# A change to a kernel

A Trainium2 kernel in raw Bass for eight cores. Each change is traced through the code before it is run; then its result is given, and at the end why.

## The inputs

From the reference program:

~~~python
D_MODEL = 1024
BATCH = 8
SEQ = 4096
DEPTH = 1
HEAD_DIM = 64
MIX_WIDTH = D_MODEL
ATT_WIDTH = MIX_WIDTH // 2
CONV_WIDTH = MIX_WIDTH - ATT_WIDTH
N_ATT_HEADS = ATT_WIDTH // HEAD_DIM
N_CONV_GROUPS = CONV_WIDTH // HEAD_DIM
N_GROUPS = N_ATT_HEADS + N_CONV_GROUPS
CONV_K = 3
D_FF = 256 * ((8 * D_MODEL // 3 + 255) // 256)
Q_BLOCK = 128
N_MOD = 9
EPS = 1e-6
IN_COLS = 3 * ATT_WIDTH + N_ATT_HEADS + 3 * CONV_WIDTH
def setup_inputs(seed: int = 0) -> dict:
    key = jax.random.key(seed)
    ks = jax.random.split(key, 20)
    f32 = jnp.float32
    D = D_MODEL
    def nrm(k, shape, fan_in):
        return jax.random.normal(k, shape, f32) * (fan_in ** -0.5)
    def gain(k, n):
        return 1.0 + 0.02 * jax.random.normal(k, (n,), f32)
    return {
        "x": jax.random.normal(ks[0], (BATCH, SEQ, D), f32),
        "c": jax.random.normal(ks[1], (BATCH, D), f32),
        "ada_w": nrm(ks[2], (D, N_MOD * D), D),
        "ada_b": 0.02 * jax.random.normal(ks[3], (N_MOD * D,), f32),
        "norm1_g": gain(ks[4], D),
        "ffn1_w_gate": nrm(ks[5], (D, D_FF), D),
        "ffn1_w_up": nrm(ks[6], (D, D_FF), D),
        "ffn1_w_down": nrm(ks[7], (D_FF, D), D_FF),
        "norm2_g": gain(ks[8], D),
        "w_in": nrm(ks[9], (D, IN_COLS), D),
        "forget_bias": 3.0 + 3.0 * jax.random.uniform(ks[10], (N_ATT_HEADS,), f32),
        "conv_w": nrm(ks[11], (CONV_K, CONV_WIDTH), CONV_K),
        "group_norm_g": gain(ks[12], MIX_WIDTH),
        "w_out": nrm(ks[13], (MIX_WIDTH, D), MIX_WIDTH),
        "norm3_g": gain(ks[14], D),
        "ffn2_w_gate": nrm(ks[15], (D, D_FF), D),
        "ffn2_w_up": nrm(ks[16], (D, D_FF), D),
        "ffn2_w_down": nrm(ks[17], (D_FF, D), D_FF),
        "final_g": gain(ks[18], D),
    }
~~~

## The kernel

This version passes the check below. Parts that the changes do not touch are left out, as marked.

~~~python
from contextlib import ExitStack
import numpy as np
import concourse.bass as bass
import concourse.mybir as mybir
from concourse.bass_utils import run_bass_kernel_spmd
F32 = mybir.dt.float32
BF16 = mybir.dt.bfloat16
AF = mybir.ActivationFunctionType
ALU = mybir.AluOpType
NB = 8
TB = 512
NFC = 22
EPS = 1e-6
NEG = -30000.0
FH = ((0, 12), (12, 10))
NSLOT = 5
NSLOT1 = 8
TAIL = 60
REST = 70
N_CONST = 19
IN_UNITS = [(0, 256), (256, 256), (512, 256), (768, 256), (1024, 256), (1280, 264),
            (1544, 256), (1800, 256), (2056, 256), (2312, 256), (2568, 256), (2824, 256)]
IN_ORDER = (4, 5, 0, 1, 2, 3, 8, 10, 6, 9, 11, 7)
class Eng:
    def __init__(self, e):
        self.e = e
        self.seen = {}
    def wait_ge(self, sem, n):
        if n > self.seen.get(id(sem), 0):
            self.e.wait_ge(sem, n)
            self.seen[id(sem)] = n
class Banks:
    def __init__(self, banks):
        self.banks = banks
        self.turn = {}
        self.until = {}
        self.bank = {}
        self.end = {}
    def next(self, ring):
        k = self.turn.get(ring, 0)
        self.turn[ring] = k + 1
        return ring[k % len(ring)]
    def take(self, name, b, sem, n):
        self.bank[name] = b
        before = self.until.get(b)
        self.until[b] = (sem, n)
        return before
    def close(self, name):
        self.end[name] = len(self.end) + 1
    def tile(self, name):
        return self.banks[self.bank[name]]
WIDE = (0, 1, 2, 3, 4, 5, 6, 7)
FRING = (6, 7)
EARLY = 4
FRING4 = (2, 6, 3, 7)
def build_program():
    nc = bass.Bass("TRN2", target_bir_lowering=False)
    def din(name, shape):
        return nc.dram_tensor(name, shape, F32, kind="ExternalInput")
# ... lines 60 to 72 left out
    out_d = nc.dram_tensor("outc", [NB, 128, 8 * TB], F32, kind="ExternalOutput")
    def dscr(name, shape, dt=BF16):
        return nc.dram_tensor(name, shape, dt, kind="Internal")
# ... lines 76 to 82 left out
    hm_d = dscr("hms", [NB, 128, 8 * TB])
    with ExitStack() as st:
        base = [nc.sbuf_base + (-nc.sbuf_base) % 64]
        def at(name, off, shape, dt):
            return nc.alloc_sbuf_tensor_at(name, shape, dt, offset=off)
        def room(nbytes):
            off = base[0]
            base[0] += nbytes + (-nbytes) % 32
            return off
        def sem(name):
            return st.enter_context(nc.semaphore(name))
# ... lines 94 to 96 left out
        KT = at("KT", o_arena, [128, 4, 8 * TB], BF16)
# ... lines 98 to 119 left out
        sl = [at(f"sl{k}", o_pt + 3072 + 1024 * k, [128, TB], BF16) for k in range(3)]
        csb = at("csb", o_pt, [128, TB], F32)
        y1 = [at(f"y1{k}", o_pt + 2048 + 2048 * k, [128, TB], F32) for k in range(2)]
        o_osb = room(4096)
        osb = [at(f"osb{k}", o_osb + 2048 * k, [128, TB], F32) for k in range(2)]
        o_sq = room(4096)
        sq = [at(f"sq{k}", (o_sq if k < 4 else o_osb) + 1024 * (k % 4), [128, TB], BF16) for k in range(8)]
        nt = [at(f"nt{k}", room(2048), [128, TB], F32) for k in range(2)]
        osq = [at(f"osq{k}", o_sq + 1024 * k, [128, TB], BF16) for k in range(2)]
        o_gsrc = room(8192)
        gsrc = [at(f"gsrc{k}", o_gsrc + 2048 * k, [128, TB], F32) for k in range(4)]
        ada_late = [at(f"ada_late{k}", o_gsrc + 4096 * k, [128, 1024], F32) for k in range(2)]
        rs = [at(f"rs{k}", room(2048), [128, TB], F32) for k in range(2)]
# ... lines 133 to 159 left out
        pbanks = [st.enter_context(nc.psum_tensor(f"pb{k}", [128, 512], F32)) for k in range(8)]
# ... lines 161 to 167 left out
        d_ada = [sem(f"d_ada{k}") for k in range(5)]
        d_adl = [sem(f"d_adl{k}") for k in range(2)]
        d_adg = [sem(f"d_adg{k}") for k in range(2)]
        d_x = [sem(f"d_x{k}") for k in range(2)]
        d_x1s = [sem(f"d_x1s{k}") for k in range(2)]
        d_x1l = [sem(f"d_x1l{k}") for k in range(2)]
        d_hms = [sem(f"d_hms{k}") for k in range(8)]
        d_hm7 = sem("d_hm7")
        d_hml = sem("d_hml")
        d_out = [sem(f"d_out{k}") for k in range(2)]
        pe_done = sem("pe_done")
        p_const, p_ones = sem("p_const"), sem("p_ones")
        a_scol, a_sq, a_ln, a_rs = sem("a_scol"), sem("a_sq"), sem("a_ln"), sem("a_rs")
        a_h1, a_h2, a_h3 = sem("a_h1"), sem("a_h2"), sem("a_h3")
        a_silu, a_th, a_csb, a_bsb, a_y1 = sem("a_silu"), sem("a_th"), sem("a_csb"), sem("a_bsb"), sem("a_y1")
        a_gsq, a_gln, a_grs, a_q, a_v = sem("a_gsq"), sem("a_gln"), sem("a_grs"), sem("a_q"), sem("a_v")
        a_gcs, a_gcl, a_gcr = sem("a_gcs"), sem("a_gcl"), sem("a_gcr")
# ... lines 185 to 189 left out
        v_yT, v_k, v_z, v_v, v_cum, v_g = sem("v_yT"), sem("v_k"), sem("v_z"), sem("v_v"), sem("v_cum"), sem("v_g")
        v_bias, v_po, v_out, v_f = sem("v_bias"), sem("v_po"), sem("v_out"), sem("v_f")
        G = Banks(pbanks)
# ... lines 193 to 198 left out
        def nkb_of(i):
            return 4 * i + 4
        def pair_steps(i):
            return [(pr, kb) for pr in range(4) for kb in range(nkb_of(i))]
        def step0(i):
            return sum(4 * nkb_of(j) for j in range(i))
        def norms_in_order():
            order = [("n1", 0), ("n1", 1), ("n1", 2)]
            for i in range(2, NB):
                order += [("n2", i - 1), ("n1", i + 1)]
            order.append(("n2", NB - 1))
            for i in range(1, NB):
                order.append(("n3", i - 1))
                if i < NB - 1:
                    order.append(("nf", i - 1))
            order += [("n3", NB - 1), ("nf", NB - 2), ("nf", NB - 1)]
            return order
        def ada_at(i, t):
            if i == 0:
                return range(32 + 16 * min(t, 11) // 11, 32 + 16 * min(t + 1, 11) // 11)
            if i == 1:
                return range(48 + 32 * t // NFC, 48 + 32 * (t + 1) // NFC)
            t += NFC * (i - 3)
            return range(80 + 64 * max(0, t) // 88, min(144, 80 + 64 * max(0, t + 1) // 88))
        def later(i, t, n):
            return (i + (t + n) // NFC, (t + n) % NFC)
        HALF_AT = {}
        LOAD_AT = {}
        for i_ in range(NB):
            for t_ in range(NFC):
                for k_ in ada_at(i_, t_):
                    if k_ % 8 == 7:
                        HALF_AT[later(i_, t_, 2 if i_ > 0 else 1)] = k_ // 8
                    if k_ % 2 == 1 and 24 <= k_ // 2 + 2 < 72:
                        LOAD_AT.setdefault(later(i_, t_, 1), []).append(k_ // 2 + 2)
        NORMS = norms_in_order()
        sq_before = {}
        for m, name in enumerate(NORMS):
            norm_no[name] = m
            sq_before[name] = 8 * m
        def tensor_program(e):
            pe = Eng(e)
            def open_group(name, sem, n, bank=None):
                before = G.take(name, G.next(WIDE) if bank is None else bank, sem, n)
                if before is not None:
                    pe.wait_ge(before[0], before[1])
                return G.tile(name)
            def close_group(mm, name):
                mm.then_inc(pe_done, 1)
                G.close(name)
            def unit(name):
                if name not in unit_no:
                    n = unit_no[name] = len(unit_no)
                    pe.wait_ge(d_ws[n % NSLOT], 16 * (n // NSLOT + 1))
                return wsl[unit_no[name] % NSLOT]
            def unit_used(name, group):
                unit_end[unit_no[name]] = G.end[group]
            def mod_half(n):
                v, hc = n // 2, n % 2
                pe.wait_ge(v_ada, 8 * n + 8)
                ps = open_group(("mod", v, hc), v_modc, n + 1)
                for f in range(4):
                    mm = e.matmul(ps[:, f:f + 1], mod_acc[n % 2][:, f * 128:(f + 1) * 128], ones_f[:, 0:1],
                                  start=True, stop=True)
                close_group(mm, ("mod", v, hc))
            def norm_stats(kind, i):
                m = norm_no[(kind, i)]
                ps = open_group((kind, i), a_ln, m + 1)
                for dc in range(8):
                    pe.wait_ge(a_sq, sq_before[(kind, i)] + dc + 1)
                    mm = e.matmul(ps[:], mean_b[:], sq[dc][:], start=(dc == 0), stop=(dc == 7))
                close_group(mm, (kind, i))
            def ffn1(i):
                for h, (f0, nf) in enumerate(FH):
                    for fc in range(f0, f0 + nf):
                        n = NFC * i + fc
                        for kind, W, sem in (("g1", W1g, a_silu), ("u1", W1u, v_act)):
                            if i == 0 and fc % 2 == 0:
                                pe.wait_ge(d_w1[fc + (kind == "u1")], 16)
                            ps = open_group((kind, i, fc), sem, n + 1)
                            for kc in range(8):
                                pe.wait_ge(a_h1, 8 * i + kc + 1)
                                mm = e.matmul(ps[:], W[:, fc, kc, :], hT[:, kc, :], start=(kc == 0), stop=(kc == 7))
                            close_group(mm, (kind, i, fc))
# ... lines 283 to 288 left out
                    for dc in range(8):
                        m = 16 * i + 8 * h + dc
                        ps = open_group(("d1", i, h, dc), v_dn1, m + 1)
                        if i == 0:
                            pe.wait_ge(d_wc1[dc], 16 * (h + 1))
                        else:
                            pe.wait_ge(d_ws1[dc], 16 * (2 * i + h - 1))
                        dv = wd1[m % NSLOT1][:, 0:nf * 128].rearrange("p (j d) -> p j d", j=nf)
                        for j in range(nf):
                            pe.wait_ge(v_act, NFC * i + f0 + j + 1)
                            mm = e.matmul(ps[:], dv[:, j, :], actT[:, j, :], start=(j == 0), stop=(j == nf - 1))
                        close_group(mm, ("d1", i, h, dc))
            def gn_conv(i, n):
                pe.wait_ge(a_gcs, 4 * i + n + 1)
                ps = open_group(("gc", i, n), a_gcl, 4 * i + n + 1, n % 2 if i <= EARLY else 2 * (n % 2))
                mm = e.matmul(ps[:], blk_b[:], sq[n % 2][:], start=True, stop=True)
                close_group(mm, ("gc", i, n))
            tile_no = [0]
            def in_proj(i):
                if i > 0:
                    pe.wait_ge(d_hml, 16 * i)
                v0v = unit(("in", i, 4))[:, 0:2048].rearrange("p (k f) -> p k f", k=8)
                v1v = unit(("in", i, 5))[:, 0:2112].rearrange("p (k f) -> p k f", k=8)
                for tt in range(4):
                    n = 4 * i + tt
                    for what, wv, nw, sem in (("v0", v0v, 256, a_v), ("v1", v1v, 264, v_v)):
                        ps = open_group((what, i, tt), sem, n + 1)
                        for kc in range(8):
                            if i == 0:
                                pe.wait_ge(a_h1, 8 * NB + kc + 1)
                            mm = e.matmul(ps[:, 0:nw], hT[:, kc, tt * 128:(tt + 1) * 128], wv[:, kc, :],
                                          start=(kc == 0), stop=(kc == 7))
# ... lines 321 to 323 left out
                for u in range(4):
# ... lines 325 to 339 left out
                    if u == 2:
                        pe.wait_ge(v_z, 3 * i + 3)
                        ps = open_group(("cum", i), v_cum, 2 * i + 2)
                        e.matmul(ps[:, 0:32], tri_f[:], sp_[:].rearrange("p a h -> p (a h)"), start=True, stop=True)
# ... lines 344 to 346 left out
                for cc in range(4):
                    for what, u0, sem in (("C", 8, a_csb), ("X", 10, v_u), ("B", 6, a_bsb)):
# ... lines 349 to 355 left out
                        unit_used(wname, (what, i, cc))
            def ffn2(i, rings):
                for h, (f0, nf) in enumerate(FH):
                    for j in range(nf):
                        fc = f0 + j
                        n = NFC * i + fc
                        for kind, sem in (("g2", v_sg), ("u2", v_act2)):
                            wname = (kind, i, fc // 2)
                            wv = unit(wname)[:, 0:2048].rearrange("p (k f) -> p k f", k=8)
                            ps = open_group((kind, i, fc), sem, n + 1, G.next(rings[-1]))
                            for kc in range(8):
                                pe.wait_ge(a_h3, 8 * i + kc + 1)
                                mm = e.matmul(ps[:], wv[:, kc, (fc % 2) * 128:(fc % 2 + 1) * 128], hF[:, kc, :],
                                              start=(kc == 0), stop=(kc == 7))
                                if kc == 7:
                                    close_group(mm, (kind, i, fc))
                                    unit_used(wname, (kind, i, fc))
                                yield (kind, i, fc) if kc == 7 else None
                    for dc in range(8):
                        wname = ("d2", i, h, dc)
                        dv = unit(wname)[:, 0:nf * 128].rearrange("p (j d) -> p j d", j=nf)
                        ps = open_group(("d2", i, h, dc), v_dn2, 16 * i + 8 * h + dc + 1, G.next(rings[-1]))
                        for j in range(nf):
                            pe.wait_ge(v_act2, NFC * i + f0 + j + 1)
                            mm = e.matmul(ps[:], dv[:, j, :], actT[:, j, :], start=(j == 0), stop=(j == nf - 1))
                            if j == nf - 1:
                                close_group(mm, ("d2", i, h, dc))
                                unit_used(wname, ("d2", i, h, dc))
                            yield ("d2", i, h, dc) if j == nf - 1 else None
            def attention(i):
                steps = pair_steps(i)
                nkb = nkb_of(i)
                rings = [FRING4 if i <= EARLY else FRING]
                fgen = ffn2(i - 1, rings) if i > 0 else iter(())
                done = [0]
                def fill(upto, key):
                    while done[0] < upto:
                        name = next(fgen)
                        done[0] += 1
                        if name is not None:
                            closed.setdefault(key, []).append(name)
                def qk(s):
                    pr, kb = steps[s]
                    dq = kb - 4 * i
                    n0 = max(0, dq) * 128
                    pe.wait_ge(a_q, 4 * i + pr + 1)
                    pe.wait_ge(v_k, 4 * (kb // 4) + pr + 1)
                    t = tile_no[0] % 2 if i > EARLY else 0
                    tile_no[0] += 1
                    both = []
                    for half in range(2):
                        ps = open_group(("s", i, s, half), a_p, 2 * (step0(i) + s) + half + 1, 2 * t + half)
                        both.append(ps)
                    for half in range(2):
                        b0 = 64 * half
                        mm = e.matmul(both[half][:, n0:TB], KT[b0:b0 + 64, pr, kb * 128:(kb + 1) * 128],
                                      qT[b0:b0 + 64, pr, n0:TB], start=True, stop=(dq < 0))
                        if dq < 0:
                            close_group(mm, ("s", i, s, half))
                    if dq >= 0:
                        for half in range(2):
                            mm = e.matmul(both[half][:, n0:n0 + 128], ident_b[:], mask_b[:], start=False, stop=True)
                            close_group(mm, ("s", i, s, half))
                def pv(s):
                    pr, kb = steps[s]
                    n0 = max(0, kb - 4 * i) * 128
                    for half in range(2):
                        k = 2 * (step0(i) + s) + half
                        if kb == 0:
                            open_group(("po", i, pr, half), v_po, 8 * i + 2 * pr + half + 1, 4 + half)
                        po = G.tile(("po", i, pr, half))
                        pe.wait_ge(a_v, 4 * i + 4)
                        pe.wait_ge(v_v, 4 * i + 4)
                        pe.wait_ge(p_ones, 1)
                        pe.wait_ge(a_p, k + 1)
                        c0 = 2 * half
                        mm = e.matmul(po[:, n0:TB], Vc[:, kb, pr, c0:c0 + 128], pt[(2 * s + half) % 6][:, n0:TB],
                                      start=(kb == 0), stop=(kb == nkb - 1))
                        if kb == nkb - 1:
                            close_group(mm, ("po", i, pr, half))
                def gn_att(pr):
                    pe.wait_ge(a_gsq, 8 * i + 2 * pr + 2)
                    t = tile_no[0] % 2 if i > EARLY else 0
                    tile_no[0] += 1
                    ps = open_group(("ga", i, pr), a_gln, 4 * i + pr + 1, 2 * t)
                    e.matmul(ps[:], wa_b[0:65, :], osq[0][0:65, :], start=True, stop=False)
                    mm = e.matmul(ps[:], wb_b[:], osq[1][:], start=False, stop=True)
                    close_group(mm, ("ga", i, pr))
                total = 528 - TAIL if i > 0 else 0
                if i == NB - 1:
                    total = 528 - TAIL - REST
                qk(0)
                for s in range(len(steps)):
                    if s + 1 < len(steps) and i > EARLY:
                        qk(s + 1)
                    fill(total * (2 * s + 1) // (2 * len(steps)), (i, s))
                    if s + 1 < len(steps) and i <= EARLY:
                        qk(s + 1)
                    pv(s)
                    fill(total * (2 * s + 2) // (2 * len(steps)), (i, s))
                    if s >= nkb and s % nkb == 2:
                        gn_att(s // nkb - 1)
                    if s == 3 or (s == 5 and i > 0):
# ... lines 459 to 466 left out
                gn_att(3)
                if i > 0:
                    fill(total + TAIL, (i, last))
                rings.append(WIDE)
                return fgen
            def out_proj(i):
                for dc in range(8):
                    wname = ("o", i, dc // 2)
                    wv = unit(wname)[:, 0:2048].rearrange("p (k f) -> p k f", k=8)
                    ps = open_group(("out", i, dc), v_out, 8 * i + dc + 1)
                    for n_, kc in enumerate((4, 5, 6, 7, 0, 1, 2, 3)):
                        pe.wait_ge(v_yT, 12 * i + (kc - 3 if kc >= 4 else 4 + 2 * kc + 2))
                        mm = e.matmul(ps[:], wv[:, kc, (dc % 2) * 128:(dc % 2 + 1) * 128], yT[:, kc, :],
                                      start=(n_ == 0), stop=(n_ == 7))
                    close_group(mm, ("out", i, dc))
                    unit_used(wname, ("out", i, dc))
                    if dc == 2 and 0 < i < NB - 1:
                        norm_stats("nf", i - 1)
            pe.wait_ge(p_const, N_CONST)
            norm_stats("n1", 0)
            for n in range(4):
                mod_half(n)
# ... lines 489 to 505 left out
        def scalar_program(e):
            act = Eng(e)
            def group(name):
                act.wait_ge(pe_done, G.end[name])
                return G.tile(name)
            def square(kind, i, dc):
                name = (kind, i)
                if kind == "n1":
                    act.wait_ge(d_x[i % 2], 16 * (i // 2 + 1))
                    if i >= 3:
                        act.wait_ge(d_hms[dc], 16 * (i - 2))
                elif kind == "n2":
                    act.wait_ge(v_dn1, 16 * i + 8 + dc + 1)
                elif kind == "n3":
                    act.wait_ge(pe_done, G.end[("ga", i, 3)])
                    act.wait_ge(v_out, 8 * i + dc + 1)
                else:
                    act.wait_ge(pe_done, G.end[("ga", min(i + 1, NB - 1), 3)])
                    act.wait_ge(v_yT, 12 * min(i + 2, NB))
                    act.wait_ge(v_dn2, 16 * i + 8 + dc + 1)
                m = norm_no[name]
                if m > 0:
                    act.wait_ge(pe_done, G.end[NORMS[m - 1]])
                e.activation(sq[dc][:], xb[i % 2][:, dc, :], AF.Square).then_inc(a_sq, 1)
            def rstd(kind, i):
                m = norm_no[(kind, i)]
# ... lines 532 to 546 left out
            def h1(i):
                if i > 0:
                    act.wait_ge(pe_done, G.end[("u1", i - 1, NFC - 1)])
                for dc in range(8):
                    act.wait_ge(v_nm1, 8 * i + dc + 1)
                    c0 = dc if i < NB else 24 + dc
                    e.activation(hT[:, dc, :], nt[dc % 2][:], AF.Identity, bias=modc[:, c0:c0 + 1],
                                 scale=1.0).then_inc(a_h1, 1)
            def h2(i, dc):
                n = 8 * (i - 1) + dc
                act.wait_ge(v_nm2, n + 1)
                if i < NB - 1:
                    dst = sq[dc][:]
                else:
                    dst = h7[:, dc, :]
                e.activation(dst, nt[dc % 2][:], AF.Identity, bias=modc[:, 24 + dc:25 + dc],
                             scale=1.0).then_inc(a_h2, 1)
            def store_h2(i, dc):
                n = 8 * (i - 1) + dc
                act.wait_ge(a_h2, n + 1)
                e.dma_start(out=hm_d[i][:, dc * TB:(dc + 1) * TB], in_=sq[dc][:]).then_inc(d_hms[dc], 16)
            def h3(i, dc):
                act.wait_ge(v_nm3, 8 * i + dc + 1)
                if i == 0 and dc == 0:
                    act.wait_ge(d_hm7, 16)
                e.activation(hF[:, dc, :], nt[dc % 2][:], AF.Identity, bias=modc[:, 48 + dc:49 + dc],
                             scale=1.0).then_inc(a_h3, 1)
            def load_rows(i, t):
                for p in LOAD_AT.get((i, t), ()):
                    act.wait_ge(v_ada, 2 * p - 2)
                    e.dma_start(out=ada_late[p % 2][:], in_=ada_d[p // 8, p // 4 % 2, p % 4]).then_inc(d_adg[p % 2], 16)
            def ffn1(i):
                for fc in range(NFC):
# ... lines 580 to 586 left out
                        square("n2", i - 1, 2 * fc - 1)
                    if i > 1 and fc == 6:
                        rstd("n2", i - 1)
                    if i > 1 and 7 <= fc <= 10:
                        h2(i - 1, 2 * fc - 14)
                        h2(i - 1, 2 * fc - 13)
                    if i > 1 and 8 <= fc <= 11:
                        store_h2(i - 1, 2 * fc - 16)
                        store_h2(i - 1, 2 * fc - 15)
                    if 16 <= fc <= 19:
                        square("n1", i + 1, 2 * fc - 32)
                        square("n1", i + 1, 2 * fc - 31)
                rstd("n1", i + 1)
                h1(i + 1)
            gcr = [nt[0], nt[1], rs[0], rs[1]]
            def gc_square(i, n):
                act.wait_ge(v_cv, 4 * i + n + 1)
                if n >= 2:
                    act.wait_ge(pe_done, G.end[("gc", i, n - 2)])
                e.activation(sq[n % 2][:], gsrc[n][:], AF.Square).then_inc(a_gcs, 1)
            def gc_rstd(i, n0):
                if i == 0:
                    act.wait_ge(v_nm1, 8 * NB + 8)
# ... lines 610 to 613 left out
                for n in range(n0, n0 + 2):
                    ps = group(("gc", i, n))
                    e.activation(gcr[n][:], ps[:], AF.Ln, bias=EPS, scale=1.0).then_inc(a_gcl, 1)
                for n in range(n0, n0 + 2):
                    act.wait_ge(a_gcl, 4 * i + n + 1)
                    e.activation(gcr[n][:], gcr[n][:], AF.Exp, scale=-0.5).then_inc(a_gcr, 1)
            def gn_ln(i, pr):
                k = 4 * i + pr
                ps = group(("ga", i, pr))
                act.wait_ge(v_yT, 12 * i + (4 + 2 * pr if pr > 0 else 0))
                e.activation(gnr[:], ps[:], AF.Ln, bias=0.0, scale=1.0).then_inc(a_gln, 1)
                act.wait_ge(a_gln, k + 1)
                e.activation(gnr[:], gnr[:], AF.Exp, scale=-0.5).then_inc(a_grs, 1)
            def in_proj(i):
                kind, j = ("n2", NB - 1) if i == 0 else ("n3", i - 1)
                def norm_h(dc):
                    if i == 0:
                        h2(j, dc)
                    else:
                        h3(j, dc)
# ... lines 634 to 653 left out
                for cc in range(4):
# ... lines 655 to 662 left out
                    ps = group(("B", i, cc))
                    act.wait_ge(v_yT, 12 * i)
                    e.copy(gsrc[cc][:], ps[:]).then_inc(a_bsb, 1)
                    act.wait_ge(v_u, m + 1)
                    e.activation(y1[cc % 2][:], ubuf[cc % 2][:, 2:TB + 2], AF.Identity,
                                 scale=vecs[:, 48 + cc:49 + cc]).then_inc(a_y1, 1)
            def tanh(name):
                _, i, fc = name
                n = NFC * i + fc
                ps = group(name)
                act.wait_ge(v_sg, n - 1)
                e.activation(th[n % 2][:], ps[:], AF.Tanh, scale=0.5).then_inc(a_th, 1)
            def tanhs(key):
                for name in closed.get(key, ()):
                    if name[0] == "g2":
                        tanh(name)
            def ga_square(i, pr):
                act.wait_ge(v_po, 8 * i + 2 * pr + 2)
                if pr > 0:
                    act.wait_ge(pe_done, G.end[("ga", i, pr - 1)])
                else:
                    act.wait_ge(pe_done, G.end[("gc", i, 3)])
                e.activation(osq[0][0:65, :], osb[0][0:65, :], AF.Square).then_inc(a_gsq, 1)
                e.activation(osq[1][:], osb[1][:], AF.Square).then_inc(a_gsq, 1)
            def attention(i):
                steps = pair_steps(i)
                nkb = nkb_of(i)
                act.wait_ge(v_bias, i + 1)
                for s, (pr, kb) in enumerate(steps):
                    n0 = max(0, kb - 4 * i) * 128
                    if s == 0:
                        act.wait_ge(v_u, 4 * i + 4)
                    elif s <= 2:
                        act.wait_ge(v_cv, 4 * i + 2 + s)
                    for half in range(2):
                        k = 2 * (step0(i) + s) + half
                        h = 2 * pr + half
                        ps = group(("s", i, s, half))
                        e.activation(pt[(2 * s + half) % 6][:, n0:TB], ps[:, n0:TB], AF.Exp, bias=biasT[:, kb, h:h + 1],
                                     scale=0.125).then_inc(a_p, 1)
                    if s == 2:
                        gc_square(i, 0)
                        gc_square(i, 1)
                    if s == 4:
                        gc_rstd(i, 0)
                        gc_square(i, 2)
                        gc_square(i, 3)
                    if s == (4 if i == 0 else 6):
                        gc_rstd(i, 2)
                    if s >= nkb and s % nkb == 1:
                        ga_square(i, s // nkb - 1)
                    if s >= nkb and s % nkb == 3:
                        gn_ln(i, s // nkb - 1)
                    if s > 0:
                        tanhs((i, s - 1))
                tanhs((i, len(steps) - 1))
                ga_square(i, 3)
                tanhs((i, len(steps)))
                gn_ln(i, 3)
            def out_proj(i):
                if 0 < i < NB - 1:
                    for dc in range(8):
                        square("nf", i - 1, dc)
                    rstd("nf", i - 1)
                for dc in range(8):
                    square("n3", i, dc)
# ... lines 729 to 754 left out
        def vector_program(e):
            dve = Eng(e)
            def group(name):
                dve.wait_ge(pe_done, G.end[name])
                return G.tile(name)
# ... lines 760 to 799 left out
            def mod_derive(l):
                e.scalar_tensor_tensor(acol[:, l * 8:(l + 1) * 8], modc[:, (3 * l + 1) * 8:(3 * l + 2) * 8], 1.0,
                                       vecs[:, l * 8:(l + 1) * 8], ALU.add, ALU.mult).then_inc(v_mods, 1)
            def mod_gate(l):
                e.tensor_scalar(gcol[:, l * 8:(l + 1) * 8], modc[:, (3 * l + 2) * 8:(3 * l + 3) * 8],
                                (0.5, 1.0, 0.25)[l], None, ALU.mult).then_inc(v_mods, 1)
# ... lines 806 to 818 left out
            def nt_free(kind, i):
                if kind == "n1":
                    dve.wait_ge(a_h1, 8 * i + 8)
                elif kind == "n2":
                    dve.wait_ge(a_h2, 8 * i)
                else:
                    dve.wait_ge(a_h3, 8 * i + 8)
            def ada_hook(i, t):
                for k in ada_at(i, t):
                    ada_row(k)
                if (i, t) in HALF_AT:
                    mod_half(HALF_AT[(i, t)])
# ... lines 831 to 863 left out
            def gc_scale(i, n):
                dve.wait_ge(a_gcr, 4 * i + n + 1)
                e.scalar_tensor_tensor(yT[:, 4 + n, :], gsrc[n][:], vecs[:, 36 + n:37 + n], gcr[n][:],
                                       ALU.mult, ALU.mult).then_inc(v_yT, 1)
            def final_scale(i, dc):
                dve.wait_ge(a_rs, norm_no[("nf", i)] + 1)
                e.scalar_tensor_tensor(xb[i % 2][:, dc, :], xb[i % 2][:, dc, :], vecs[:, 24 + dc:25 + dc],
                                       rs[1][:], ALU.mult, ALU.mult).then_inc(v_fx, 1)
# ... lines 872 to 945 left out
            def ffn2_part(key):
                for name in closed.get(key, ()):
                    i = name[1]
                    ps = group(name)
                    if name[0] == "g2":
                        n = NFC * i + name[2]
                        dve.wait_ge(a_th, n + 1)
                        e.scalar_tensor_tensor(sg2[n % 2][:], th[n % 2][:], 1.0, ps[:],
                                               ALU.add, ALU.mult).then_inc(v_sg, 1)
                    elif name[0] == "u2":
                        n = NFC * i + name[2]
                        f0 = 0 if name[2] < 12 else 12
                        dve.wait_ge(v_sg, n + 1)
                        if name[2] == 12:
                            dve.wait_ge(pe_done, G.end[("d2", i, 0, 7)])
                        e.tensor_tensor(actT[:, name[2] - f0, :], ps[:], sg2[n % 2][:],
                                        ALU.mult).then_inc(v_act2, 1)
                    else:
                        _, i, h, dc = name
                        dve.wait_ge(v_mods, 6)
                        if h == 1:
                            dve.wait_ge(v_dn2, 16 * i + dc + 1)
                        e.scalar_tensor_tensor(xb[i % 2][:, dc, :], ps[:], gcol[:, 16 + dc:17 + dc],
                                               xb[i % 2][:, dc, :], ALU.mult, ALU.add).then_inc(v_dn2, 1)
            def po_copy(i, pr):
                if pr > 0:
                    dve.wait_ge(a_gsq, 8 * i + 2 * pr)
                    dve.wait_ge(v_yT, 12 * i + 4 + 2 * pr)
                dve.wait_ge(a_f, i + 1)
                for half, np_ in ((0, 65), (1, 128)):
                    h = 2 * pr + half
                    ps = group(("po", i, pr, half))
                    e.tensor_tensor(osb[half][0:np_, :].rearrange("p (a t) -> p a t", a=4),
                                    ps[0:np_, :].rearrange("p (a t) -> p a t", a=4),
                                    fsc[0:np_, :, h][:, :, None].broadcast_to([np_, 4, 128]),
                                    ALU.mult).then_inc(v_po, 1)
            def ga_scale(i, pr):
                dve.wait_ge(a_grs, 4 * i + pr + 1)
                dve.wait_ge(v_po, 8 * i + 2 * pr + 2)
                for half in range(2):
                    b0 = 64 * half
                    e.scalar_tensor_tensor(yT[b0:b0 + 64, pr, :], osb[half][b0:b0 + 64, :],
                                           vecs[b0:b0 + 64, 32 + pr:33 + pr], gnr[b0:b0 + 64, :],
                                           ALU.mult, ALU.mult).then_inc(v_yT, 1)
            def attention(i):
                steps = pair_steps(i)
                nkb = nkb_of(i)
                for s in range(len(steps)):
                    if s >= nkb and s % nkb == 0:
                        po_copy(i, s // nkb - 1)
                    ffn2_part((i, s))
                    if s == 4 or (s == 6 and i > 0):
                        gc_scale(i, s - 4)
                        gc_scale(i, s - 3)
                        if i == 0:
                            gc_scale(i, 2)
                            gc_scale(i, 3)
                    if s >= nkb and s % nkb == 3:
                        ga_scale(i, s // nkb - 1)
                po_copy(i, 3)
                ffn2_part((i, len(steps)))
                ga_scale(i, 3)
            def out_proj(i):
                dve.wait_ge(v_mods, 4)
                if i > 0:
                    dve.wait_ge(d_x1l[i % 2], 16 * ((i + 1) // 2))
                for dc in range(8):
                    ps = group(("out", i, dc))
                    e.scalar_tensor_tensor(xb[i % 2][:, dc, :], ps[:], gcol[:, 8 + dc:9 + dc],
                                           xb[i % 2][:, dc, :], ALU.mult, ALU.add).then_inc(v_out, 1)
                    if 0 < i < NB - 1 and dc >= 4:
                        final_scale(i - 1, 2 * dc - 8)
                        final_scale(i - 1, 2 * dc - 7)
# ... lines 1019 to 1037 left out
            nt_free("n3", NB - 2)
            dve.wait_ge(v_yT, 12 * NB)
            for dc in range(8):
                nm("n3", NB - 1, dc)
# ... lines 1042 to 1052 left out
            def converted(source):
                c = conv_no[source]
                sp.wait_ge(d_conv[c % 8], 16 * (c // 8 + 1))
            def load_d1(i, h):
                nf = FH[h][1]
                for dc in range(8):
                    m = 16 * i + 8 * h + dc
                    sp.wait_ge(pe_done, G.end[("d1", (m - 8) // 16, (m - 8) // 8 % 2, dc)])
                    sp.wait_ge(d_s1s[dc], 16 * (h + 1))
                    e.dma_start(out=wd1[dc][:, 0:nf * 128],
                                in_=s1d[h * 8 + dc][:, 0:nf * 128]).then_inc(d_ws1[dc], 16)
            def keep_d1(h):
                nf = FH[h][1]
                for dc in range(8):
                    sp.wait_ge(d_wc1[dc], 16 * (h + 1))
                    e.dma_start(out=s1d[h * 8 + dc][:, 0:nf * 128],
                                in_=wd1[dc][:, 0:nf * 128]).then_inc(d_s1s[dc], 16)
            def load(name, src, ncol, source):
                n = unit_no[name]
                if n >= NSLOT:
                    sp.wait_ge(pe_done, unit_end[n - NSLOT])
                elif n < 4:
                    sp.wait_ge(pe_done, G.end[("d1", NB - 1, 1, min(4, (4224 * (n + 1) - 1) // 3072))])
                else:
                    sp.wait_ge(v_modc, 18)
                converted(source)
                e.dma_start(out=wsl[n % NSLOT][:, 0:ncol], in_=src).then_inc(d_ws[n % NSLOT], 16)
            def load_ada(v):
                for p in range(8 * v, 8 * v + 8):
                    if v < 2:
                        if p >= 5:
                            sp.wait_ge(v_ada, 2 * p - 8)
                        e.dma_start(out=ada_early[p % 5][:], in_=ada_d[v, p // 4 % 2, p % 4]).then_inc(d_ada[p % 5], 16)
                    else:
                        sp.wait_ge(v_ada, max(32, 2 * p - 2))
                        e.dma_start(out=ada_late[p % 2][:], in_=ada_d[v, p // 4 % 2, p % 4]).then_inc(d_adl[p % 2], 16)
            def load_x(i):
                if i >= 2:
                    sp.wait_ge(d_x1s[i % 2], 16 * (i // 2))
                if i >= 3:
                    sp.wait_ge(v_nm2, 8 * (i - 2))
                src = x_d[i] if i < NB else x1_d[0]
                e.dma_start(out=xb[i % 2][:].rearrange("p a t -> p (a t)"), in_=src).then_inc(d_x[i % 2], 16)
            def store_x1(i):
                sp.wait_ge(v_dn1, 16 * i + 16)
                e.dma_start(out=x1_d[i], in_=xb[i % 2][:].rearrange("p a t -> p (a t)")).then_inc(d_x1s[i % 2], 16)
# ... lines 1099 to 1128 left out
        def gpsimd_program(e):
            gp = Eng(e)
            count = [0]
            def const(op):
                op.then_inc(p_const, 1)
                count[0] += 1
                gp.wait_ge(p_const, count[0])
            def load_w1(u):
                src = w1g_d if u % 2 == 0 else w1u_d
                W = W1g if u % 2 == 0 else W1u
                k = u // 2
                e.dma_start(out=W[:, 2 * k:2 * k + 2, :, :].rearrange("p a k f -> p (a k f)"),
                            in_=src[k]).then_inc(d_w1[u], 16)
# ... lines 1142 to 1165 left out
            def cast_d1(h):
                nf = FH[h][1]
                for dc in range(8):
                    if h == 1:
                        gp.wait_ge(pe_done, G.end[("d1", 0, 0, dc)])
                        gp.wait_ge(d_s1s[dc], 16)
                    elif dc >= 5:
                        gp.wait_ge(v_ada, 32)
                    e.dma_start(out=wd1[dc][:, 0:nf * 128],
                                in_=w1d_d[h * 8 + dc][:, 0:nf * 128]).then_inc(d_wc1[dc], 16)
            def conv(name, out_ap, in_ap):
                c = conv_no[name] = len(conv_no)
                if c >= 8:
                    gp.wait_ge(d_conv[c % 8], 16 * (c // 8))
                e.dma_start(out=out_ap, in_=in_ap).then_inc(d_conv[c % 8], 16)
            todo = [(("in", u), sin[u][:, 0:8 * IN_UNITS[u][1]], win_d[u][:, 0:8 * IN_UNITS[u][1]]) for u in IN_ORDER]
            todo += [(("o", u), sout[u], wout_d[u]) for u in range(4)]
            for h, (f0, nf) in enumerate(FH):
                for u in range(f0 // 2, (f0 + nf) // 2):
                    todo += [(("g2", u), s2g[u], w2g_d[u]), (("u2", u), s2u[u], w2u_d[u])]
                for k in range(8 * h, 8 * h + 8):
                    todo.append((("d2", k), s2d[k][:, 0:nf * 128], w2d_d[k][:, 0:nf * 128]))
            gp.wait_ge(v_ada, 28)
            for u in range(12):
                load_w1(u)
            cast_d1(0)
            for u in range(12, 22):
                load_w1(u)
            cast_d1(1)
            for c, (name, out_ap, in_ap) in enumerate(todo):
                t = 2 * NFC + 128 * c // len(todo)
                gp.wait_ge(pe_done, G.end[("u1", t // NFC, t % NFC)])
                conv(name, out_ap, in_ap)
            gp.wait_ge(pe_done, G.end[("u1", NB - 1, NFC - 1)])
            e.memset(Vc[:, :, :, 64:66], 1.0).then_inc(p_ones, 1)
            def load_h(i):
                gp.wait_ge(pe_done, G.end[("B", i - 1, 3)])
                if i < NB - 1:
                    for dc in range(8):
                        gp.wait_ge(d_hms[dc], 16 * i)
                else:
                    gp.wait_ge(d_hm7, 16)
                e.dma_start(out=hT[:].rearrange("p a t -> p (a t)"), in_=hm_d[i]).then_inc(d_hml, 16)
            def load_x1(i):
                if i == 1:
                    gp.wait_ge(d_x1s[1], 16 * (NB // 2))
                    gp.wait_ge(v_nm2, 8 * (NB - 1))
                else:
                    gp.wait_ge(d_out[i % 2], 16 * (i // 2))
                e.dma_start(out=xb[i % 2][:].rearrange("p a t -> p (a t)"), in_=x1_d[i]).then_inc(d_x1l[i % 2], 16)
            def store_out(i):
                gp.wait_ge(v_fx, 8 * i + 8)
                e.dma_start(out=out_d[i], in_=xb[i % 2][:].rearrange("p a t -> p (a t)")).then_inc(d_out[i % 2], 16)
            gp.wait_ge(a_h2, 8 * (NB - 1))
            e.dma_start(out=hm_d[NB - 1], in_=h7[:].rearrange("p a t -> p (a t)")).then_inc(d_hm7, 16)
            load_x1(1)
            for i in range(NB):
# ... lines 1223 to 1228 left out
            for dc in range(8):
                gp.wait_ge(v_fx, 8 * (NB - 1) + dc + 1)
                e.dma_start(out=out_d[NB - 1][:, dc * TB:(dc + 1) * TB], in_=xb[(NB - 1) % 2][:, dc, :]).then_inc(d_out[1], 16)
            gp.wait_ge(d_out[0], 16 * (NB // 2))
            gp.wait_ge(d_out[1], 16 * (NB // 2 - 1 + 8))
        with nc.Block() as block:
            block.tensor(tensor_program)
# ... lines 1236 to 1240 left out
_CACHE = {}
def _col(v):
    return np.ascontiguousarray(np.asarray(v, np.float32).reshape(-1, 128).T)
def _units(w, first, ncol):
    return w[:, first:first + ncol].reshape(8, 128, ncol).transpose(1, 0, 2).reshape(128, 8 * ncol)
def _ffn_resident(w):
    return np.ascontiguousarray(w.reshape(8, 128, 11, 2, 128).transpose(2, 1, 3, 0, 4).reshape(11, 128, 2048))
def _down(w):
    out = np.zeros((16, 128, 1536), np.float32)
    for h, (f0, nf) in enumerate(FH):
        for dc in range(8):
            t = w[f0 * 128:(f0 + nf) * 128, dc * 128:(dc + 1) * 128].reshape(nf, 128, 128)
            out[h * 8 + dc, :, 0:nf * 128] = t.transpose(1, 0, 2).reshape(128, nf * 128)
    return out
# ... lines 1255 to 1296 left out
~~~

## The check

Each version is built for the chip and then run in the instruction-level simulator with its race detector on. The run must end, and the outputs must be finite and agree with the reference within bounds. A version can fail by a data race, a semaphore race, a deadlock, NaN or inf, wrong values, a read of memory that it has not written, or a refusal by the build. The simulator fills memory that was never written with NaN and refuses most reads of bytes that still belong to an earlier tile.

## Change 1, to the kernel above

~~~diff
--- before.py
+++ after.py
@@ -231,6 +231,9 @@
                         HALF_AT[later(i_, t_, 2 if i_ > 0 else 1)] = k_ // 8
                     if k_ % 2 == 1 and 24 <= k_ // 2 + 2 < 72:
                         LOAD_AT.setdefault(later(i_, t_, 1), []).append(k_ // 2 + 2)
+        KORDER = (4, 5, 6, 7, 0, 1, 2, 3)
+        YT_AT = [6, 8, 10, 12, 1, 2, 3, 4]
+        NLATE = 7
         NORMS = norms_in_order()
         sq_before = {}
         for m, name in enumerate(NORMS):
@@ -300,7 +303,7 @@
                         close_group(mm, ("d1", i, h, dc))
             def gn_conv(i, n):
                 pe.wait_ge(a_gcs, 4 * i + n + 1)
-                ps = open_group(("gc", i, n), a_gcl, 4 * i + n + 1, n % 2 if i <= EARLY else 2 * (n % 2))
+                ps = open_group(("gc", i, n), a_gcl, 4 * i + n + 1, n % 2 if 1 <= i <= EARLY else 2 * (n % 2))
                 mm = e.matmul(ps[:], blk_b[:], sq[n % 2][:], start=True, stop=True)
                 close_group(mm, ("gc", i, n))
             tile_no = [0]
@@ -385,7 +388,7 @@
             def attention(i):
                 steps = pair_steps(i)
                 nkb = nkb_of(i)
-                rings = [FRING4 if i <= EARLY else FRING]
+                rings = [FRING4 if 1 <= i <= EARLY else FRING]
                 fgen = ffn2(i - 1, rings) if i > 0 else iter(())
                 done = [0]
                 def fill(upto, key):
@@ -400,7 +403,7 @@
                     n0 = max(0, dq) * 128
                     pe.wait_ge(a_q, 4 * i + pr + 1)
                     pe.wait_ge(v_k, 4 * (kb // 4) + pr + 1)
-                    t = tile_no[0] % 2 if i > EARLY else 0
+                    t = 0 if 1 <= i <= EARLY else tile_no[0] % 2
                     tile_no[0] += 1
                     both = []
                     for half in range(2):
@@ -435,7 +438,7 @@
                             close_group(mm, ("po", i, pr, half))
                 def gn_att(pr):
                     pe.wait_ge(a_gsq, 8 * i + 2 * pr + 2)
-                    t = tile_no[0] % 2 if i > EARLY else 0
+                    t = 0 if 1 <= i <= EARLY else tile_no[0] % 2
                     tile_no[0] += 1
                     ps = open_group(("ga", i, pr), a_gln, 4 * i + pr + 1, 2 * t)
                     e.matmul(ps[:], wa_b[0:65, :], osq[0][0:65, :], start=True, stop=False)
@@ -446,10 +449,10 @@
                     total = 528 - TAIL - REST
                 qk(0)
                 for s in range(len(steps)):
-                    if s + 1 < len(steps) and i > EARLY:
+                    if s + 1 < len(steps) and not 1 <= i <= EARLY:
                         qk(s + 1)
                     fill(total * (2 * s + 1) // (2 * len(steps)), (i, s))
-                    if s + 1 < len(steps) and i <= EARLY:
+                    if s + 1 < len(steps) and 1 <= i <= EARLY:
                         qk(s + 1)
                     pv(s)
                     fill(total * (2 * s + 2) // (2 * len(steps)), (i, s))
@@ -470,16 +473,25 @@
                 rings.append(WIDE)
                 return fgen
             def out_proj(i):
-                for dc in range(8):
+                def part(dc, n0, n1):
                     wname = ("o", i, dc // 2)
                     wv = unit(wname)[:, 0:2048].rearrange("p (k f) -> p k f", k=8)
-                    ps = open_group(("out", i, dc), v_out, 8 * i + dc + 1)
-                    for n_, kc in enumerate((4, 5, 6, 7, 0, 1, 2, 3)):
-                        pe.wait_ge(v_yT, 12 * i + (kc - 3 if kc >= 4 else 4 + 2 * kc + 2))
+                    if n0 == 0:
+                        open_group(("out", i, dc), v_out, 8 * i + dc + 1)
+                    ps = G.tile(("out", i, dc))
+                    for n_ in range(n0, n1):
+                        kc = KORDER[n_]
+                        pe.wait_ge(v_yT, 12 * i + YT_AT[kc])
                         mm = e.matmul(ps[:], wv[:, kc, (dc % 2) * 128:(dc % 2 + 1) * 128], yT[:, kc, :],
                                       start=(n_ == 0), stop=(n_ == 7))
-                    close_group(mm, ("out", i, dc))
-                    unit_used(wname, ("out", i, dc))
+                    if n1 == 8:
+                        close_group(mm, ("out", i, dc))
+                        unit_used(wname, ("out", i, dc))
+                for dc in range(8):
+                    if dc == 0:
+                        for d in range(4):
+                            part(d, 0, NLATE)
+                    part(dc, NLATE if dc < 4 else 0, 8)
                     if dc == 2 and 0 < i < NB - 1:
                         norm_stats("nf", i - 1)
             pe.wait_ge(p_const, N_CONST)
@@ -561,10 +573,6 @@
                     dst = h7[:, dc, :]
                 e.activation(dst, nt[dc % 2][:], AF.Identity, bias=modc[:, 24 + dc:25 + dc],
                              scale=1.0).then_inc(a_h2, 1)
-            def store_h2(i, dc):
-                n = 8 * (i - 1) + dc
-                act.wait_ge(a_h2, n + 1)
-                e.dma_start(out=hm_d[i][:, dc * TB:(dc + 1) * TB], in_=sq[dc][:]).then_inc(d_hms[dc], 16)
             def h3(i, dc):
                 act.wait_ge(v_nm3, 8 * i + dc + 1)
                 if i == 0 and dc == 0:
@@ -590,9 +598,6 @@
                     if i > 1 and 7 <= fc <= 10:
                         h2(i - 1, 2 * fc - 14)
                         h2(i - 1, 2 * fc - 13)
-                    if i > 1 and 8 <= fc <= 11:
-                        store_h2(i - 1, 2 * fc - 16)
-                        store_h2(i - 1, 2 * fc - 15)
                     if 16 <= fc <= 19:
                         square("n1", i + 1, 2 * fc - 32)
                         square("n1", i + 1, 2 * fc - 31)
@@ -991,8 +996,10 @@
                 steps = pair_steps(i)
                 nkb = nkb_of(i)
                 for s in range(len(steps)):
-                    if s >= nkb and s % nkb == 0:
+                    if i == 0 and s >= nkb and s % nkb == 0:
                         po_copy(i, s // nkb - 1)
+                    if i > 0 and s % nkb == nkb - 1:
+                        po_copy(i, s // nkb)
                     ffn2_part((i, s))
                     if s == 4 or (s == 6 and i > 0):
                         gc_scale(i, s - 4)
@@ -1002,7 +1009,8 @@
                             gc_scale(i, 3)
                     if s >= nkb and s % nkb == 3:
                         ga_scale(i, s // nkb - 1)
-                po_copy(i, 3)
+                if i == 0:
+                    po_copy(i, 3)
                 ffn2_part((i, len(steps)))
                 ga_scale(i, 3)
             def out_proj(i):
@@ -1192,10 +1200,19 @@
             for u in range(12, 22):
                 load_w1(u)
             cast_d1(1)
+            def store_h2(i):
+                for dc in range(8):
+                    gp.wait_ge(a_h2, 8 * (i - 1) + dc + 1)
+                    e.dma_start(out=hm_d[i][:, dc * TB:(dc + 1) * TB], in_=sq[dc][:]).then_inc(d_hms[dc], 16)
+            stored = 1
             for c, (name, out_ap, in_ap) in enumerate(todo):
                 t = 2 * NFC + 128 * c // len(todo)
+                while stored < NB - 1 and t >= NFC * (stored + 1) + 9:
+                    store_h2(stored)
+                    stored += 1
                 gp.wait_ge(pe_done, G.end[("u1", t // NFC, t % NFC)])
                 conv(name, out_ap, in_ap)
+            assert stored == NB - 1
             gp.wait_ge(pe_done, G.end[("u1", NB - 1, NFC - 1)])
             e.memset(Vc[:, :, :, 64:66], 1.0).then_inc(p_ones, 1)
             def load_h(i):
~~~

### Trace

1. The hunks, in order.
- New names `KORDER`, `YT_AT`, `NLATE`.
- `gn_conv`, `rings`, `qk`, `gn_att` and the `qk(s + 1)` place: attention 0 leaves the EARLY scheme. It uses PSUM banks 0 to 3 in two alternating tiles, with gc groups on banks 0 and 2.
- `out_proj` on the tensor queue: four `out` groups run 7 of 8 matmuls, then finish. It touches WIDE banks, `wsl` units, `v_yT`, `v_out`.
- `store_h2` leaves the ACT queue for the gpsimd queue, among the `conv` DMAs. It touches `sq`, `hm_d`, `d_hms`, `a_h2`.
- DVE `po_copy` for i > 0 moves to the pair's last step, before `ffn2_part`. It touches `osb`, banks 4 and 5, `v_po`.

2. Constants. The old wait was `kc - 3 if kc >= 4 else 4 + 2 * kc + 2`. For kc 4..7 that is 1..4, and for kc 0..3 it is 6, 8, 10, 12. `YT_AT` holds these at the same indices, and `KORDER` is the old order. This closes equal.

3. Attention 0 banks. FH filling is empty there (`iter(())`), so `rings` is unused. Both schemes give `qk(s + 1)` then `pv(s)`. Only banks change: s=0 on 0,1; s=1 on 2,3; s=4 on 0,1.
- Can the gc groups block? The printed condition `s == 3 or (s == 5 and i > 0)` puts the gc point of attention 0 at s=3 (its body is left out). By then qk(4) holds banks 0,1 and qk(3) holds 2,3. gc0 on bank 0 waits for `a_p` 9, the exp of step 4. ACT issues that before `gc_rstd(i, 0)`. gc1 on bank 2 waits for exp 3.
- gc2 and gc3 wait for `a_gcl` 1 and 2 from that `gc_rstd`. ACT then does `gc_square` 2 and 3 and the second `gc_rstd`, all before exp 5. qk(5) on banks 2,3 waits for gc3's `a_gcl` and exp 3. No cycle appears.

4. `gn_att` in attention 0. At s=6 eight tiles were taken, so t=0 and bank 0, last used by qk(6): exp 6 frees it. ACT reads it in `gn_ln` at s=7. qk(8) takes t=1, after exp 7; qk(9) takes bank 0 after `a_gln` 1, which ACT gives before exp 8. At s=10 the index is 13, t=1, bank 2, last used by qk(10): exp 10. The last one follows the same alternation. `pt` reuse is unchanged, since qk(s) still follows pv(s-2) and exp(s) overwrites what pv(s-3) read. Every bank passes through `G.take`, so the handover into out_proj 0 is covered by `until`.

5. `out_proj` groups. Opening order is out0, out1, out2, out3, then `nf` (0 < i < 7), then out4..7. Closing order is out0, out1, out2, nf, out3.., as before.
- Is `pe_done` still matched? `close_group` sits at the actual last matmul, so `G.end` follows issue order, and the Trainium skill says matmuls complete in program order.
- Do open groups disturb each other's accumulation? The skill's PSUM page says a start clears bits over one whole bank. Four successive entries of WIDE are four different banks, so each start clears only its own. `start=(n_ == 0)` and `stop=(n_ == 7)` each occur once per group.
- Can opening out3 early deadlock? Its bank's previous user predates these four groups, being at most three turns apart in an eight-bank ring. In the printed orders DVE does `ffn2_part((i, len(steps)))` and `ga_scale(i, 3)` before its `out_proj`, and ACT does `gn_ln(i, 3)` first. None needs an `out` group. With `nf`, out7 is the ninth and reuses out0's bank, whose `v_out` follows out0's close. The caller in the tensor program's left-out lines is not needed for this.

6. Units. `unit` is first called for o0, then o1 during the early parts, then o2, o3. Numbers are unchanged. Two of five slots are held together; loading o1 waits for `unit_end[n - 5]`, an older unit. `unit_used` ends o0 at out1 and o1 at out3. This closes.

7. `store_h2` schedule. `todo` has 12 + 4 + 20 + 18 = 54 entries. t starts at 44 and ends at 44 + 128·53//54 = 169. Store 1 needs t ≥ 53: c=4 gives 53. Store 6 needs t ≥ 163: c=50 gives 162 and c=51 gives 164. The assert holds with stored = 7.

8. Does the move deadlock ACT? `square("n1", i + 1)` at fc 16 of ffn1(i) waits for `d_hms` at 16·(i−1), i.e. store i−1. Gpsimd reaches it after waiting at most for u1 at t ≤ 22·i + 8, before fc 9 of the same ffn1, and for older conv DMAs. `a_h2` 8(i−2)+dc+1 comes from ACT at fc 7..10. For i=7 the wait is 96, met by store 6. Before the loop, `cast_d1(1)` must be issued for PE to finish ffn1(0) anyway. No cycle.

9. Ordering of the moved store. Its read of `sq[dc]` follows `gp.wait_ge(a_h2, 8 * (i - 1) + dc + 1)`, the same count as the old `n + 1`. The next printed overwriter, `square("n1", …)`, waits for the store's full 16. Could two stores share one semaphore in flight? h2(j+1) follows ACT's wait for 16·j, and store j+1 follows h2(j+1), so no. The removed ACT wait on `a_h2` also ordered h2's write before ACT's own overwrite; the `d_hms` wait now implies that. `load_h` still waits for 16·i on the same semaphores. A bf16 copy on the gpsimd queue is a legal DMA without a cast.

10. `po_copy` before `ffn2_part((i, s))`. DVE now waits for pv(s) before consuming groups closed under key (i, s). PE issues the first-half fill under that key before pv(s). Does that fill need its own groups consumed?
- For i=1 there are 32 steps: 468/64 gives 7 or 8 matmuls per half. FRING4 reuses a bank four groups later, at least 24 matmuls after the close. A `d2` matmul j=11 needs u2(11), closed 12 matmuls earlier; for the second half j=9 is 10 later. Both exceed 8, so those groups closed under key s−1 or before.
- For i=5, FRING has two banks: reuse comes at least 8 matmuls after the close, and a half has 2 or 3. For i=7 it is 398/256, at most 2. No wait falls inside the window.

11. The ACT side of that wait. pv(s) needs exp(s), which ACT issues after `tanhs((i, s - 2))`; these need `v_sg` from DVE's parts up to s−2, already ahead of `po_copy`. DVE's part s−1 needs `tanhs((i, s - 1))`, after exp(s), and qk(s) was issued in step s−1. No cycle.

12. `osb` hazards. For pr > 0, `a_gsq` and `v_yT` 12i+4+2pr still guard it; ga_square and ga_scale of pr−1 happen at offsets 1 and 3, before offset nkb−1 ≥ 7, and gc_scale is finished by s=6. For pr=0, `osb` overlaps sq[4..7]; the `pe_done` wait for `po` covers PE's earlier reads of the n3 statistics. Next-pair pv still waits for `v_po`. The last pair lands at s = 4·nkb−1, before `ga_square(i, 3)` needs it.

13. No fault was found. The riskiest change is `po_copy` blocking ahead of `ffn2_part`; the line that closes it is `fill(total * (2 * s + 1) // (2 * len(steps)), (i, s))`, whose at most 8 matmuls are fewer than any dependence distance that could close a cycle. The forecast is that the version passes; some uncertainty remains in the left-out lines.

Verdict before the run: it passes the check (chance of passing: 85 in 100).

### Result

The version passed the check. It also gave the right result on a Trainium2 chip.

## Why change 1 passed

A near version read memory that it had not written, or went out of bounds:

~~~text
RuntimeError: Attempt to read data for sbuf tensor sq40_96 (id: 59) accessed memory that's potentially conflicting with
  - sq0_98 (line 87, 
~~~

From that version to this one (the hunks that bear on the fault; 5 others are left out):

~~~diff
--- before.py
+++ after.py
@@ -124,5 +124,4 @@
         osb = [at(f"osb{k}", o_osb + 2048 * k, [128, TB], F32) for k in range(2)]
         o_sq = room(4096)
-        sq4 = [at(f"sq4{k}", (o_sq, o_osb)[k], [128, 4 * TB], BF16) for k in range(2)]
         sq = [at(f"sq{k}", (o_sq if k < 4 else o_osb) + 1024 * (k % 4), [128, TB], BF16) for k in range(8)]
         nt = [at(f"nt{k}", room(2048), [128, TB], F32) for k in range(2)]
@@ -1198,13 +1201,13 @@
                 load_w1(u)
             cast_d1(1)
-            def store_h2(i, hc):
-                gp.wait_ge(a_h2, 8 * (i - 1) + 4 * hc + 4)
-                e.dma_start(out=hm_d[i][:, 4 * hc * TB:4 * (hc + 1) * TB], in_=sq4[hc][:]).then_inc(d_hms[hc], 16)
+            def store_h2(i):
+                for dc in range(8):
+                    gp.wait_ge(a_h2, 8 * (i - 1) + dc + 1)
+                    e.dma_start(out=hm_d[i][:, dc * TB:(dc + 1) * TB], in_=sq[dc][:]).then_inc(d_hms[dc], 16)
             stored = 1
             for c, (name, out_ap, in_ap) in enumerate(todo):
                 t = 2 * NFC + 128 * c // len(todo)
                 while stored < NB - 1 and t >= NFC * (stored + 1) + 9:
-                    store_h2(stored, 0)
-                    store_h2(stored, 1)
+                    store_h2(stored)
                     stored += 1
                 gp.wait_ge(pe_done, G.end[("u1", t // NFC, t % NFC)])
~~~

The change moves the `hm_d` store from the ACT queue to the gpsimd queue, and its riskiest access is the DMA's read of `sq`. The passing version reads `in_=sq[dc][:]`, the tensor into which `h2` writes through `dst = sq[dc][:]`, after `gp.wait_ge(a_h2, 8 * (i - 1) + dc + 1)`. So the bytes have been written, under that name, before the read.

The near version read the same bytes through a second tensor: `sq4[hc][:]`, 4 * TB bf16 (4096 bytes) placed at `o_sq` or `o_osb`, over four `sq` tiles. Nothing printed writes `sq4`. The message names `sq40_96` as the tensor read and `sq0_98` as a conflicting owner. It does not name the instruction; `store_h2(stored, 0)` is the only printed reader, so it is the likely one. The deciding rule comes from the check and the message: most reads of bytes that still belong to another tile are refused, as this one was.

The near version waited for `8 * (i - 1) + 4 * hc + 4`, which covers all four writes of its half. Its fault is thus the name and not a missing wait. The near version's guard against overwriting is not printed, so what a chip would have stored is not settled here.

Overwriting is held off by `act.wait_ge(d_hms[dc], 16 * (i - 2))` in `square`. The eight semaphores match the eight DMAs per store.

The trace in hindsight. The forecast was right. Step 9 decided the moved store: it matched the read of `sq[dc]` to its `a_h2` count and the next overwriter to `d_hms`. It did not ask whether the read used the writer's tensor name, which is what the near version got wrong. Recounted: `todo` has 54 entries, t runs from 44 to 169, store 6 falls at c=51 (t=164), and the last wait is 96. In step 10, 468/64 gives 7 or 8 matmuls per half against distances of 10, 12 and 24, as stated.

Step 3 leaned on the left-out body of tensor `attention`; the pass settles in the simulator that no deadlock arises there, and the chip run gave the right result.

To carry over. When a store is moved to another queue, check that it reads each buffer through the tensor its producer wrote, as well as after the producer's count: a wider alias laid over the same bytes is refused by this checker even when the wait is right.
